# A change to a kernel

A Trainium2 kernel in Tile for eight cores. Each change is traced through the code before it is run; then its result is given, and at the end why.

## The inputs

From the reference program:

~~~python
D_MODEL = 2048
BATCH = 1
SEQ = 512
DEPTH = 2
N_MIXERS = 4
MIX_WIDTH = D_MODEL
GROUP_WIDTH = MIX_WIDTH // N_MIXERS
HEAD_DIM = 128
N_HEADS = GROUP_WIDTH // HEAD_DIM
GLA_DK = HEAD_DIM // 2
GLA_DV = HEAD_DIM
GLA_RANK = 16
GLA_GATE_NORM = 16.0
GLA_CHUNK = 64
SWA_KV_HEADS = N_HEADS // 2
SWA_WINDOW = 128
DIFF_DQK = HEAD_DIM // 2
DIFF_BLOCK = 128
GDN_CONV = 4
GDN_CHUNK = 64
NORM_EPS = 1e-6
PROJ_SIZES = (
    N_HEADS * GLA_DK, N_HEADS * GLA_DK, N_HEADS * GLA_DV, GLA_RANK, GROUP_WIDTH,
    N_HEADS * HEAD_DIM, SWA_KV_HEADS * HEAD_DIM, SWA_KV_HEADS * HEAD_DIM, GROUP_WIDTH,
    N_HEADS * 2 * DIFF_DQK, N_HEADS * 2 * DIFF_DQK, N_HEADS * HEAD_DIM, GROUP_WIDTH,
    3 * GROUP_WIDTH, N_HEADS, N_HEADS, GROUP_WIDTH,
)
PROJ_WIDTH = 7192
kernel_name = "hybrid_parallel_heads_gla_swa_diff_gdn"
_drawn_inputs = setup_float32
def setup_float32(seed: int = 0) -> dict:
    key = jax.random.key(0)
    ks = jax.random.split(key, 20)
    f32 = jnp.float32
    nrm = lambda k, shape: jax.random.normal(k, shape, f32)
    dt = jnp.exp(jax.random.uniform(ks[17], (DEPTH, N_HEADS), f32) * (math.log(0.1) - math.log(0.001)) + math.log(0.001))
    return {
        'x': nrm(ks[0], (BATCH, SEQ, D_MODEL)),
        'norm_g': 1.0 + 0.02 * nrm(ks[1], (DEPTH, D_MODEL)),
        'w_in': nrm(ks[2], (DEPTH, D_MODEL, PROJ_WIDTH)) * D_MODEL ** -0.5,
        'w_out': nrm(ks[3], (DEPTH, MIX_WIDTH, D_MODEL)) * MIX_WIDTH ** -0.5,
        'gla_w_lr2': nrm(ks[4], (DEPTH, GLA_RANK, N_HEADS * GLA_DK)) * GLA_RANK ** -0.5,
        'gla_b_lr2': 0.1 * nrm(ks[5], (DEPTH, N_HEADS * GLA_DK)),
        'gla_norm_g': 1.0 + 0.02 * nrm(ks[6], (DEPTH, GLA_DV)),
        'swa_q_norm_g': 1.0 + 0.02 * nrm(ks[7], (DEPTH, HEAD_DIM)),
        'swa_k_norm_g': 1.0 + 0.02 * nrm(ks[8], (DEPTH, HEAD_DIM)),
        'swa_sinks': nrm(ks[9], (DEPTH, N_HEADS)),
        'diff_q_norm_g': 1.0 + 0.02 * nrm(ks[10], (DEPTH, DIFF_DQK)),
        'diff_k_norm_g': 1.0 + 0.02 * nrm(ks[11], (DEPTH, DIFF_DQK)),
        'diff_lambda': 0.1 * nrm(ks[12], (DEPTH, 4, DIFF_DQK)),
        'diff_subln_g': 1.0 + 0.02 * nrm(ks[13], (DEPTH, HEAD_DIM)),
        'gdn_conv_w': nrm(ks[14], (DEPTH, GDN_CONV, 3 * GROUP_WIDTH)) * GDN_CONV ** -0.5,
        'gdn_A_log': jnp.log(jax.random.uniform(ks[15], (DEPTH, N_HEADS), f32, 1.0, 16.0)),
        'gdn_dt_bias': dt + jnp.log(-jnp.expm1(-dt)),
        'gdn_norm_g': 1.0 + 0.02 * nrm(ks[16], (DEPTH, HEAD_DIM)),
    }
def setup_float32(seed=0):
    import zlib
    import numpy as np
    out = dict(_drawn_inputs(seed))
    spreads = {}
    factors = {'gla_b_lr2': 3.2,
     'gla_norm_g': 6.782,
     'swa_q_norm_g': 8.0,
     'swa_k_norm_g': 8.0,
     'diff_q_norm_g': 8.0,
     'diff_k_norm_g': 8.0,
     'diff_lambda': 4.35,
     'diff_subln_g': 8.0,
     'gdn_norm_g': 7.168,
     'swa_sinks': 64.0}
    for name, (base, spread) in spreads.items():
        noise = np.random.default_rng([zlib.crc32(name.encode()), seed]).standard_normal(out[name].shape)
        drawn = base * np.exp(spread * noise) if base else spread * noise
        out[name] = __import__('jax').numpy.asarray(drawn.astype(out[name].dtype))
    for name, factor in factors.items():
        out[name] = (out[name] * factor).astype(out[name].dtype)
    return out
def setup_inputs():
    return {k: jnp.asarray(v).astype(jnp.bfloat16) for k, v in setup_float32(0).items()}
~~~

## The kernel

This version passes the check below. Parts that the changes do not touch are left out, as marked.

~~~python
import math
import numpy as np
import ml_dtypes
import concourse.bass as bass
from concourse import mybir
F32 = mybir.dt.float32
F16 = mybir.dt.float16
BF16 = mybir.dt.bfloat16
ACT = mybir.ActivationFunctionType
ALU = mybir.AluOpType
AX = mybir.AxisListType
EPS = 1e-6
D = 2048
T = 512
NT = 4
# ... lines 16 to 26 left out
def _consts():
# ... lines 28 to 45 left out
    c["c16"] = np.concatenate([ident, lv[0], lv[0].T] + [-m.T for m in lv[1:]] + [strict, upper, gmask], axis=1).astype(np.float16)
# ... lines 47 to 49 left out
    sb, sc = s[0::2], s[1::2]
# ... lines 51 to 63 left out
def kernel(tc, ins, outs):
    nc = tc.nc
    out = outs[0]
    x = ins["x"]
    w_in = ins["w_in"]
    w_out = ins["w_out"]
# ... lines 70 to 75 left out
    cst = es.enter_context(tc.sbuf_pool(name="cst", bufs=1))
    wp = es.enter_context(tc.sbuf_pool(name="wp", bufs=1))
    big = es.enter_context(tc.sbuf_pool(name="big", bufs=1))
    nc.scalar.preload_act_table_set("natural_log_exp_and_others")
    xg = [big.tile([128, 8, T], F16, name=f"xg{e}") for e in range(2)]
# ... lines 81 to 85 left out
    nc.scalar.dma_start(out=gr[:], in_=ins["norm_g"][:, :].rearrange("l (e p) -> (l e) p", p=128))
# ... lines 87 to 89 left out
    R = {}
    R["conv"] = rows
    for i in range(3):
        nc.gpsimd.dma_start(
            out=prm_r[rows:rows + 8, :],
            in_=ins["gdn_conv_w"].rearrange("l j c -> (l j) c")[:, bass.ds(h * 128 + i * 512, 128)],
# ... lines 96 to 101 left out
    id16 = c16[:, 0:128]
# ... lines 103 to 133 left out
    def load_w(l, a, b, after=None):
        for o, n, src in segs[a:b]:
            if after is not None:
# ... lines 137 to 146 left out
    for nm in ("gla_norm_g", "swa_q_norm_g", "swa_k_norm_g", "diff_subln_g", "gdn_norm_g"):
        nc.sync.dma_start(out=prm_r[rows:rows + 2, :], in_=ins[nm][:, :])
        R[nm] = rows
        rows += 2
    for nm in ("diff_q_norm_g", "diff_k_norm_g"):
        nc.sync.dma_start(out=prm_r[rows:rows + 2, 0:64], in_=ins[nm][:, :])
        R[nm] = rows
        rows += 2
    prm = cst.tile([128, 64], F32, name="prm")
    rstd = [cst.tile([128, NT], F32, name=f"rstd{l}") for l in range(2)]
    x1g = [cst.tile([128, T], F16, name=f"x1g{e}") for e in range(2)]
    x1r = [cst.tile([128, T], F16, name=f"x1r{e}") for e in range(2)]
# ... lines 159 to 162 left out
    nc.vector.memset(eps_c[:], EPS)
    def rsqrt_ln(dst, src):
        nc.scalar.activation(dst, src, ACT.Ln, bias=eps_c[:])
        nc.scalar.activation(dst, dst, ACT.Exp, scale=-0.5)
    nhalf = cst.tile([128, 8], F32, name="nhalf")
    nc.vector.memset(nhalf[:], -0.5)
    def rsqrt(dst, src, eps=EPS):
        n = dst.shape[1]
        if isinstance(eps, float):
            nc.vector.tensor_scalar(dst, src, eps, None, op0=ALU.add)
        else:
            nc.vector.tensor_tensor(dst, src, eps, op=ALU.add)
        nc.gpsimd.tensor_tensor(dst, dst, nhalf[:, 0:n], op=ALU.pow)
    incs = {}
    TH = [slice(0, 256), slice(256, 512)]
    def gather_send(l, cc, i):
        if i == 4:
            incs[l, 4] = cc.remote_dma_broadcast_einops(ssall[:], ssq[:], remote_sem=cc.sems[5 * l + 4], repeat="R p f -> S p R f")
        else:
            th, e = TH[i // 2], i % 2
            incs[l, i] = cc.remote_dma_broadcast_einops(xg[e][:, :, th], x1g[e][:, th], remote_sem=cc.sems[5 * l + i], repeat="R p f -> S p R f")
    def gather_recv(l, cc, sb):
        for i in range(4):
            cc.wait_inc(cc.sems[5 * l + i], incs[l, i], acquire=[xg[i % 2][:, :, TH[i // 2]]])
        cc.wait_inc(cc.sems[5 * l + 4], incs[l, 4], acquire=[ssall[:]])
        sst = sb.tile([128, NT], F32, name="sst")
        nc.vector.tensor_reduce(sst[:], ssall[:].rearrange("p r t -> p t r"), axis=AX.X, op=ALU.add)
        rsqrt(rstd[l][:], sst[:])
    ysend = [[cst.tile([128, T], F16, name=f"ysend_{e}") for e in range(3)]] * 2
    yall = [[big.tile([128, 8, T], F16, name=f"yall_{e}") for e in range(2)]] * 2
    skv = [big.tile([128, 8, T], F16, name=f"skv{l}") for l in range(2)]
    nc.vector.memset(ysend[0][2][:], 0.0)
# ... lines 195 to 197 left out
    for i, nm in enumerate(("swa_sinks", "gdn_A_log", "gdn_dt_bias")):
        nc.gpsimd.dma_start(out=hp[:, i, :, :], in_=ins[nm][:, :].flatten().partition_broadcast(128).rearrange("p (l f) -> p l f", l=2))
# ... lines 200 to 205 left out
    with tc.psum_pool(name="ps0", bufs=1) as ps0, tc.sbuf_pool(name="jk", bufs=2) as jk:
# ... lines 207 to 209 left out
        for e in range(2):
            tp = ps0.tile([128, NT, 128], BF16, name="xtp", bufs=2)
# ... lines 212 to 216 left out
            else:
                nc.scalar.activation(x1g[e][:], tpf, ACT.Copy, scale=goh[:, e:e + 1])
        for t in range(NT):
            junk = jk.tile([128, 256], BF16, name="junk")
            nc.scalar.activation(junk[:], xown[:, t, :], ACT.Square, scale=D ** -0.5, accum_out=ssq[:, t:t + 1])
    dqT = dkT = wlr = lam = hsel = WTl = None
    gsc = cst.tile([128, 3, 2], F32, name="gsc")
    def setup(cc, ps, sb, is_a):
        nonlocal dqT, dkT, wlr, lam, hsel, WTl
        warm = ps.tile([128, 512], F32, name="acc")
        for _ in range(40):
            nc.tensor.matmul(warm[:, 0:256], lhsT=x1g[1][:, 0:128], rhs=x1g[1][:, 0:256], start=True, stop=True)
        if is_a:
            load_w(0, 1, 3, after=x1g[1][:, 0:1])
        for t_, nm, a, b in ((c32, "c32", *((384, 642) if is_a else (0, 384))), (c16, "c16", 0, 128 if is_a else 1408)):
            nc.gpsimd.tensor_copy(t_[0:1, a:a + 1], x1g[1][0:1, 0:1])
            nc.sync.dma_start(out=t_[:, a:b], in_=C[nm][:, a:b])
# ... lines 234 to 240 left out
        if is_a:
            dqT = sb.tile([66, 2, T], F16, name="dqT")
            dkT = sb.tile([66, 2, T], F16, name="dkT")
# ... lines 244 to 246 left out
            nc.gpsimd.dma_start(out=wlr[0:16, :, :], in_=ins["gla_w_lr2"][:, :, bass.ds(h64, 64)].rearrange("l r c -> r l c"))
            nc.gpsimd.dma_start(out=wlr[16:17, :, :], in_=ins["gla_b_lr2"][:, bass.ds(h64, 64)].rearrange("l (o c) -> o l c", o=1))
            lamb = sb.tile([128, 2, 256], BF16, name="lamb")
            nc.gpsimd.dma_start(out=lamb[:], in_=ins["diff_lambda"][:, :, :].flatten().partition_broadcast(128).rearrange("p (l f) -> p l f", l=2))
# ... lines 251 to 255 left out
        if is_a:
# ... lines 257 to 261 left out
            nc.vector.tensor_reduce(lsum[:], ltmp[:], axis=AX.X, op=ALU.add)
# ... lines 263 to 265 left out
            for l in range(2):
                nc.vector.tensor_scalar(lam[:, l:l + 1], lam[:, l:l + 1], -lam_init[l], None, op0=ALU.add)
        else:
# ... lines 269 to 272 left out
            nc.vector.tensor_reduce(hsel[:].rearrange("p a b -> p (a b)"), tmp6[:].rearrange("p a b c -> p (a b) c"), axis=AX.X, op=ALU.add)
    lam_init = [0.8 - 0.6 * math.exp(-0.3 * l) for l in range(2)]
    def params(ps, is_a):
        pp = ps.tile([128, 128], BF16, name="sd")
        nc.tensor.transpose(pp[:], prm_r[:], idbf)
        nc.vector.tensor_copy(prm[:], pp[:, 0:64])
        if is_a:
            r0 = R["diff_q_norm_g"]
            nc.vector.tensor_scalar(gsc[:, 0, :], prm[:, r0:r0 + 2], 0.125, None, op0=ALU.mult)
            r0 = R["diff_subln_g"]
            for l in range(2):
                nc.vector.tensor_scalar(gsc[:, 2, l:l + 1], prm[:, r0 + l:r0 + l + 1], (1.0 - lam_init[l]) * 128 ** 0.5, None, op0=ALU.mult)
        else:
            r0 = R["swa_q_norm_g"]
            nc.vector.tensor_scalar(gsc[:, 1, :], prm[:, r0:r0 + 2], 128 ** -0.5, None, op0=ALU.mult)
    B4 = [128, NT, 128]
# ... lines 289 to 311 stand in the diff
        for a in range(0, NT, 2):
            for t in range(a, a + 2):
                s = slice(t * 128, (t + 1) * 128)
                nc.vector.scalar_tensor_tensor(y[:, s], po[:, s], rs[:, t:t + 1], zs[:, s], op0=ALU.mult, op1=ALU.mult)
                last = nc.tensor.transpose(yp[:, s], y[:, s], id16)
            s = slice(a * 128, (a + 2) * 128)
            if vec:
                nc.vector.tensor_scalar(dst[:, s], yp[:, s], gain, None, op0=ALU.mult)
            elif gain is None:
                nc.scalar.activation(dst[:, s], yp[:, s], ACT.Copy)
            else:
                nc.scalar.activation(dst[:, s], yp[:, s], ACT.Copy, scale=gain)
        return last
    class Gate:
# ... lines 326 to 334 stand in the diff
                for i, k in enumerate(KO):
# ... lines 336 to 351 stand in the diff
    def proj_nat(ps, l, c0, n):
        out_ = []
        for t0, nt in ((0, NT),) if n <= 128 else ((0, 3), (3, 1)):
            p = ps.tile([128, nt, n], F32, name="pj" if t0 == 0 else "sd")
            for t in range(nt):
                for i, k in enumerate(KO):
                    nc.tensor.matmul(p[:, t, :], lhsT=xk(k, t0 + t), rhs=W[l][:, k, c0:c0 + n], start=(i == 0), stop=(i == NK - 1))
            out_.append((t0, nt, p))
        return out_
    logs = []
    def make_half(sb, nm):
        half = sb.tile([128, 1], F32, name=nm + "half")
        nc.vector.memset(half[:], 0.5)
        for v in logs:
            nc.vector.scalar_tensor_tensor(half[:], v, 0.0, half[:], op0=ALU.mult, op1=ALU.add)
        logs.clear()
        hrs = sb.tile([128, NT], F32, name=nm + "hrs")
        return half, hrs
    def head_norm(sb, pieces, groups, rs_, rs2, nm, rsq=rsqrt):
        d = 128 // groups
        ss = sb.tile([128, NT, groups], F32, name="hss" + nm)
        if groups == 1:
            jnk = sb.tile([128, 128], BF16, name="fj", bufs=2)
            for t0, nt, p in pieces:
                for t in range(nt):
                    nc.scalar.activation(jnk[:], p[:, t, :], ACT.Square, scale=d ** -0.5, accum_out=ss[:, t0 + t, :])
        else:
            sq = sb.tile(B4, F32, name="hsq", bufs=1)
            for t0, nt, p in pieces:
                nc.scalar.activation(sq[:, t0:t0 + nt, :], p, ACT.Square, scale=d ** -0.5)
            nc.vector.tensor_reduce(ss[:], sq[:].rearrange("p t (g d) -> p t g d", g=groups), axis=AX.X, op=ALU.add)
        if rs_ is not None:
            nc.vector.tensor_tensor(ss[:], ss[:], bc(rs2, groups), op=ALU.mult)
        ssf = ss[:].rearrange("p t g -> p (t g)")
        rsq(ssf, ssf)
        if rsq is rsqrt_ln:
            logs.append(ssf[:, 0:1])
        if rs_ is not None:
            nc.vector.tensor_tensor(ss[:], ss[:], bc(rs_, groups), op=ALU.mult)
        xn = sb.tile(B4, F16, name="hxn" + nm)
        for t0, nt, p in pieces:
            if groups == 1:
                for t in range(nt):
                    nc.scalar.activation(xn[:, t0 + t, :], p[:, t, :], ACT.Copy, scale=ss[:, t0 + t, :])
            else:
                fl = "p t (g d) -> p (t g) d"
                nc.vector.tensor_tensor(xn[:].rearrange(fl, g=groups), p.rearrange(fl, g=groups), bc(ss[:].rearrange("p t g -> p (t g)"), d), op=ALU.mult)
        return xn
    def arm_a(l, ps, sb, send, recv):
# ... lines 401 to 403 left out
        (_, _, p), = proj_nat(ps, l, 0, 128)
        nc.vector.tensor_tensor(ysend[l][2][:].rearrange("p (t f) -> p t f", t=NT), p[:], bc(rs_[:]), op=ALU.mult)
        send(2)
# ... lines 407 to 413 left out
        for t0, nt, p in proj_nat(ps, l, 128, 144):
            ts_ = slice(t0, t0 + nt)
            nc.vector.tensor_tensor(lr[:, ts_, 0:16], p[:, :, 128:144], bc(rs_[:, ts_], 16), op=ALU.mult)
            nc.vector.tensor_tensor(qkg[:, ts_, :], p[:, :, 0:128], bc(rs_[:, ts_]), op=ALU.mult)
        load_w(l, 6, 7, after=lr[:, 0, 0:1])
        gq = gsc[0:64, 0, l:l + 1]
        gk = prm[0:64, R["diff_k_norm_g"] + l:R["diff_k_norm_g"] + l + 1]
        for c0, dst, g in ((400, dkT, gk), (528, dqT, gq)):
            (_, _, p), = proj_nat(ps, l, c0, 128)
            xn = head_norm(sb, [(0, NT, p[:])], 2, rs_[:], rs2[:], f"a{c0}", rsqrt_ln)
            tp = ps.tile([64, 2, T], F16, name="sd")
            for t in range(NT):
                for m in range(2):
                    nc.tensor.transpose(tp[:, m, t * 128:(t + 1) * 128], xn[:, t, m * 64:(m + 1) * 64], id16)
            if c0 == 528:
                nc.scalar.activation(dst[0:64, :, :], tp[:], ACT.Copy, scale=g)
            else:
                nc.vector.tensor_scalar(dst[0:64, :, :], tp[:], g, None, op0=ALU.mult)
        load_w(l, 7, 8, after=dkT[:, 0, 0:1])
        load_w(l, 8, 9, after=dqT[:, 0, 0:1])
        tp = ps.tile([17, T], BF16, name="mm")
        for t in range(NT):
            nc.tensor.transpose(tp[:, t * 128:(t + 1) * 128], lr[:, t, :], idbf)
        lrT = sb.tile([17, T], BF16, name="a_lrT")
        nc.vector.tensor_copy(lrT[:], tp[:])
        gp = ps.tile([128, NT, 64], F32, name="mm")
        for t in range(NT):
            nc.tensor.matmul(gp[:, t, :], lhsT=lrT[:, t * 128:(t + 1) * 128], rhs=wlr[:, l, :], start=True, stop=True)
        ga = sb.tile([128, NT, 64], F32, name="a_ga")
        nc.scalar.activation(ga[:], gp[:], ACT.Abs)
        nc.scalar.activation(ga[:], ga[:], ACT.Exp, scale=-1.0)
        nc.scalar.activation(ga[:], ga[:], ACT.Ln, bias=1.0)
# ... lines 446 to 451 stand in the diff
        dp = ps.tile([64, NT, 2], F32, name="mm")
        nc.tensor.matmul(bp[:, 0, :, :], lhsT=U64, rhs=g16[:], start=True, stop=True)
        nc.tensor.matmul(bp[:, 1, :, :], lhsT=blk64, rhs=g16[:], start=True, stop=True)
        for t in range(NT):
            nc.tensor.matmul(dp[:, t, :], lhsT=g16[:, t, :], rhs=blkc, start=True, stop=True)
        dch = sb.tile([64, NT * 2], F32, name="a_dch")
        nc.scalar.activation(dch[:], dp[:].rearrange("p a b -> p (a b)"), ACT.Exp)
        eb = sb.tile([128, NT, 64], F32, name="a_eb")
        enb = sb.tile([128, NT, 64], F32, name="a_enb")
        ekb = sb.tile([128, NT, 64], F32, name="a_ekb")
        nc.scalar.activation(eb[:], bp[:, 0, :, :], ACT.Exp)
        nc.scalar.activation(enb[:], bp[:, 0, :, :], ACT.Exp, scale=-1.0)
        bs = sb.tile([128, NT, 64], F32, name="a_bs")
        nc.vector.tensor_copy(bs[:], bp[:, 0, :, :])
        nc.vector.tensor_tensor(ekb[:], bp[:, 1, :, :], bs[:], op=ALU.subtract)
# ... lines 467 to 472 left out
        tp = ps.tile([64, 2, T], BF16, name="mm")
# ... lines 474 to 476 left out
        qkT = sb.tile([64, 2, T], BF16, name="a_qkT")
        nc.scalar.activation(qkT[:], tp[:], ACT.Copy)
        (_, _, p), = proj_nat(ps, l, 272, 128)
        nc.vector.tensor_tensor(vg[:], p[:], bc(rs_[:]), op=ALU.mult)
        load_w(l, 9, 10, after=vg[:, 0, 0:1])
        if l == 0:
            load_w(1, 0, 6, after=vg[:, 0, 0:1])
        nl = sb.tile([128, NT, 2], F32, name="a_l")
        il = sb.tile([128, NT, 2], F32, name="a_il")
        pts, P = [], []
        def scores(i):
            n = (i + 1) * 128
            for m in range(2):
                sp = ps.tile([128, 512], F32, name="sd")
                nc.tensor.matmul(sp[:, 0:n], lhsT=dqT[:, m, i * 128:(i + 1) * 128], rhs=dkT[:, m, 0:n], start=True, stop=False)
                nc.tensor.matmul(sp[:, i * 128:n], lhsT=idbf, rhs=cmask, start=False, stop=True)
                nmx = sb.tile([128, 1], F32, name="a_nmx", bufs=4)
                nc.vector.tensor_reduce(nmx[:], sp[:, 0:n], axis=AX.X, op=ALU.max, negate=True)
                pe = sb.tile([128, 512], F16, name="a_P", bufs=4)
                nc.scalar.activation(pe[:, 0:n], sp[:, 0:n], ACT.Exp, bias=nmx[:], accum_out=nl[:, i, m:m + 1])
                P.append(pe)
        def weights(i):
            n = (i + 1) * 128
            cc = sb.tile([128, 1], F32, name="a_cc", bufs=4)
            nc.vector.reciprocal(il[:, i, :], nl[:, i, :])
            nc.vector.scalar_tensor_tensor(cc[:], nl[:, i, 0:1], il[:, i, 1:2], lam[:, l:l + 1], op0=ALU.mult, op1=ALU.mult)
            pw = sb.tile([128, 512], F16, name="a_pw", bufs=2)
            lastw = nc.vector.scalar_tensor_tensor(pw[:, 0:n], P[2 * i + 1][:, 0:n], cc[:], P[2 * i][:, 0:n], op0=ALU.mult, op1=ALU.add)
            tp = ps.tile([128, 512], F16, name="sd" if i > 1 else "mm")
            for j in range(i + 1):
                nc.tensor.transpose(tp[:, j * 128:(j + 1) * 128], pw[:, j * 128:(j + 1) * 128], id16)
            pt = sb.tile([128, 512], F16, name=f"a_pt{i}")
            nc.scalar.activation(pt[:, 0:n], tp[:, 0:n], ACT.Copy)
            pts.append(pt)
            if i == 0:
                load_wo(l, pt[:, 0:1])
            return lastw
        ap_ = ps.tile(B4, F32, name="mm")
        for t in range(NT):
            s = slice(t * 128, (t + 1) * 128)
# ... lines 517 to 528 left out
        for n in range(7):
            nc.vector.scalar_tensor_tensor(S[:, n + 1, :], S[:, n, :], dch[:, n:n + 1], ups[n % 2][:, n // 2, :], op0=ALU.mult, op1=ALU.add)
        nc.scalar.activation(Sb[:], S[:], ACT.Copy)
        scores(0)
        for i in range(NT):
            if i == 2:
                with tc.issue_after(lasta.ins):
                    scores(3)
            elif i < 2:
                scores(i + 1)
            lastw = weights(i)
            if i == 0:
                (_, _, p), = proj_nat(ps, l, 784, 128)
                zsg = gate_in(sb, p, hrs, "ag")
            if i == 1:
                po2 = ps.tile(B4, F32, name="mm")
                for t in range(NT):
                    nc.tensor.matmul(po2[:, t, :], lhsT=aT[:, t, :], rhs=vg[:, t, :], start=True, stop=False)
# ... lines 547 to 561 stand in the diff
        with tc.issue_after(z0.ins):
# ... lines 563 to 590 stand in the diff
        rs2 = sb.tile([128, NT], F32, name="rs2")
        nc.vector.tensor_tensor(rs2[:], rs_[:], rs_[:], op=ALU.mult)
        dg = sb.tile(B4, F32, name="b_t2", bufs=1)
        for t in range(NT):
            nc.vector.tensor_scalar(dg[:, t, :], id32, rs_[:, t:t + 1], None, op0=ALU.mult)
        def gdn_proj(i):
            p = ps.tile([128, 512], F32, name="pj")
            c0 = (272, 0, 400)[i]
            for th in TH if i == 1 else (slice(0, T),):
                for j, k in enumerate(KO):
                    nc.tensor.matmul(p[:, th], lhsT=W[l][:, k, c0:c0 + 128], rhs=xg[k % 2][:, k // 2, th], start=(j == 0), stop=(j == NK - 1))
            return p
        def gdn_in(p, i, pt, after=None):
            ct = sb.tile([128, 516], F16, name="b_ct", bufs=2)
            nc.vector.memset(ct[:, 0:3], 0.0)
            if after is None:
                nc.vector.tensor_tensor(ct[:, 3:515], p[:], rbs[:], op=ALU.mult)
            else:
                one = sb.tile([128, 1], F32, name=f"b_one{i}")
                nc.vector.tensor_scalar(one[:], after, 0.0, 1.0, op0=ALU.mult, op1=ALU.add)
# ... lines 611 to 615 left out
            th = sb.tile(B4, F16, name="th")
            thf = th[:].rearrange("p a b -> p (a b)")
            nc.scalar.activation(thf, cp[:], ACT.Tanh, scale=half[:])
            s_ = sb.tile(B4, F16, name=f"b_s{i}")
            nc.vector.scalar_tensor_tensor(s_[:].rearrange("p a b -> p (a b)"), thf, 1.0, cp[:], op0=ALU.add, op1=ALU.mult)
            return s_
        p = ps.tile([128, NT, 8], F32, name="sd")
# ... lines 623 to 627 left out
        load_w(l, 5, 6, after=ba[:, 0, 0:1])
# ... lines 629 to 632 left out
        for i in (1, 0, 2):
            for j in range(4):
                c = R["conv"] + i * 8 + l * 4 + j
                nc.vector.tensor_scalar(dw[:, i, j, :], id16, prm[:, c:c + 1], None, op0=ALU.mult)
# ... lines 637 to 642 left out
        nc.vector.tensor_reduce(ab[:].rearrange("p a t -> p t a"), ba[:].rearrange("p t (a c) -> p t a c", a=2), axis=AX.X, op=ALU.add)
        beta = sb.tile([128, NT], F32, name="b_beta")
        nc.scalar.activation(beta[:], ab[:, 0, :], ACT.Exp, scale=-1.0)
        nc.vector.tensor_scalar(beta[:], beta[:], 1.0, None, op0=ALU.add)
        nc.vector.reciprocal(beta[:], beta[:])
        xa = sb.tile([128, NT], F32, name="b_xa")
        sa = sb.tile([128, NT], F32, name="b_sa")
        nc.vector.tensor_scalar(xa[:], ab[:, 1, :], hsel[:, 2, l:l + 1], None, op0=ALU.add)
        nc.scalar.activation(sa[:], xa[:], ACT.Abs)
        nc.scalar.activation(sa[:], sa[:], ACT.Exp, scale=-1.0)
        nc.scalar.activation(sa[:], sa[:], ACT.Ln, bias=1.0)
        logs.append(sa[:, 0:1])
        half, hrs = make_half(sb, "b_")
        nc.vector.tensor_scalar(hrs[:], rs_[:], half[:], None, op0=ALU.mult)
        tl = sb.tile([128, 1], F32, name="b_tl")
        nc.scalar.activation(tl[:], half[:], ACT.Tanh)
        nc.vector.scalar_tensor_tensor(sa[:], xa[:], 0.0, sa[:], op0=ALU.max, op1=ALU.add)
# ... lines 660 to 663 left out
        gq = gsc[:, 1, l:l + 1]
        gk = prm[:, R["swa_k_norm_g"] + l:R["swa_k_norm_g"] + l + 1]
        def swa_T(xn, dst, g):
            tp = ps.tile([128, T], F16, name="sd")
            for t in range(NT):
                nc.tensor.transpose(tp[:, t * 128:(t + 1) * 128], xn[:, t, :], id16)
            nc.scalar.activation(dst[:], tp[:], ACT.Copy, scale=g)
        sqT = sb.tile([128, T], F16, name="b_sqT")
        skT = sb.tile([128, T], F16, name="b_skT")
        gb = sb.tile(B4, F32, name="b_t2", bufs=1)
# ... lines 674 to 686 left out
        x1 = sb.tile(B4, F32, name="hsq", bufs=1)
# ... lines 688 to 691 left out
        E = sb.tile(B4, F16, name="b_E")
        nc.scalar.activation(E[:], x1[:], ACT.Exp, scale=-1.0)
        sk = gdn_in(pk, 1, "mm")
        load_w(l, 6, 7, after=sk[:, 0, 0:1])
        send(2)
        Es = sb.tile(B4, F16, name="b_DB")
        DT = sb.tile(B4, F16, name="b_DT")
        nc.vector.tensor_tensor(Es[:], E[:], strict16, op=ALU.mult)
        nc.gpsimd.tensor_tensor(DT[:], E[:], upper16, op=ALU.mult)
        def raw_T(s_, nm, pt):
            tp = ps.tile([128, T], F16, name=pt)
            for t in range(NT):
                nc.tensor.transpose(tp[:, t * 128:(t + 1) * 128], s_[:, t, :], id16)
            sT = sb.tile([128, 512], F16, name="b_T" + nm)
            nc.scalar.activation(sT[:], tp[:], ACT.Copy)
            return sT
        kT = raw_T(sk, "k", "mm")
        rk = sb.tile([128, NT], F32, name="b_rk")
        r2 = sb.tile([128, 2, NT], F32, name="b_r2")
        jnk = sb.tile([128, 128], BF16, name="fj", bufs=2)
        jn2 = sb.tile([128, 128], BF16, name="fj2", bufs=1)
        for t in range(NT):
            if t % 2 == 0:
                nc.scalar.activation(jnk[:], sk[:, t, :], ACT.Square, accum_out=rk[:, t:t + 1])
            else:
                nc.vector.scalar_tensor_tensor(jn2[:], sk[:, t, :], 1.0, sk[:, t, :], op0=ALU.mult, op1=ALU.mult, accum_out=rk[:, t:t + 1])
        nc.vector.tensor_scalar(rk[:], rk[:], 4 * EPS, None, op0=ALU.add)
        nc.vector.reciprocal(r2[:, 0, :], rk[:])
        nc.vector.tensor_tensor(r2[:, 1, :], r2[:, 0, :], beta[:], op=ALU.mult)
        G = ps.tile(B4, F32, name="mm")
        for n in range(NT):
            s = slice(n * 128, (n + 1) * 128)
            nc.tensor.matmul(G[:, n, :], lhsT=kT[:, s], rhs=kT[:, s], start=True, stop=True)
        M = sb.tile(B4, F16, name="b_M")
        for n in range(NT):
            nc.vector.scalar_tensor_tensor(M[:, n, :], G[:, n, :], r2[:, 1, n:n + 1], Es[:, n, :], op0=ALU.mult, op1=ALU.mult)
        br = sb.tile([128, NT], F32, name="b_br")
        rsqrt(br[:], rk[:], 0.0)
        nc.gpsimd.tensor_tensor(br[:], br[:], beta[:], op=ALU.mult)
        (_, _, pq), = proj_nat(ps, l, 128, 128)
        sxq = head_norm(sb, [(0, NT, pq[:])], 1, rs_[:], rs2[:], "bq")
        swa_T(sxq, sqT, gq)
        load_w(l, 7, 8, after=M[:, 0, 0:1])
        sv_ = gdn_in(gdn_proj(2), 2, "sd", r2[:, 1, 0:1])
        kvl = sb.tile([128, 2, T], F16, name="b_kvl")
# ... lines 737 to 741 left out
        C0 = sb.tile(B4, F16, name="b_C", bufs=2)
        nc.vector.tensor_tensor(C0[:], M[:], lmask0, op=ALU.mult)
        wt = ps.tile(B4, F32, name="mm")
        for n in range(NT):
            nc.tensor.matmul(wt[:, n, :], lhsT=M[:, n, :], rhs=id16, start=True, stop=True)
        C0T = sb.tile(B4, F16, name="b_C", bufs=2)
# ... lines 748 to 752 left out
        for lv in range(1, 7):
# ... lines 754 to 767 left out
            if lv < 6:
                zz = ps.tile(B4, F32, name="mm")
                for n in range(NT):
                    nc.tensor.matmul(chunk(zz[:], n, 0), lhsT=id16, rhs=chunk(Tn[:], n, 0), start=True, stop=False)
                    nc.tensor.matmul(chunk(zz[:], n, 0), lhsT=WT[:, n, :], rhs=chunk(Tn[:], n, 0), start=False, stop=True)
            nc.vector.tensor_tensor(blocks(TT[:], 1), blocks(TT[:], 1), blocks(zT[:], 1), op=ALU.add)
# ... lines 774 to 785 left out
        for n in range(NT):
            nc.scalar.activation(rhs[:, n, 128:256], sk[:, n, :], ACT.Copy, scale=be[:, n:n + 1])
            nc.scalar.activation(kend[:, n, :], sk[:, n, :], ACT.Copy, scale=ex[:, 2, n:n + 1])
# ... lines 789 to 791 left out
        nl = sb.tile([128, NT], F32, name="b_nl")
# ... lines 793 to 795 left out
        for hf in range(2):
            sp = ps.tile([128, 2, 256], F32, name="sd")
# ... lines 798 to 804 left out
            s2 = slice(2 * hf, 2 * hf + 2)
            nc.vector.tensor_reduce(mx[:, s2], sp[:], axis=AX.X, op=ALU.max)
            nc.vector.tensor_scalar(nmx[:, s2], mx[:, s2], sink, -1.0, op0=ALU.max, op1=ALU.mult)
            pe = sb.tile([128, 2, 256], F16, name="b_P", bufs=1)
            tp = ps.tile([128, 2, 256], F16, name="sd")
            for c in range(2):
                i = 2 * hf + c
                nc.scalar.activation(pe[:, c, :], sp[:, c, :], ACT.Exp, bias=nmx[:, i:i + 1], accum_out=nl[:, i:i + 1])
                for j in range(2):
                    nc.tensor.transpose(tp[:, c, j * 128:(j + 1) * 128], pe[:, c, j * 128:(j + 1) * 128], id16)
            pt = sb.tile([128, 2, 256], F16, name="b_pt", bufs=1)
            nc.scalar.activation(pt[:], tp[:], ACT.Copy)
            for c in range(2):
                i = 2 * hf + c
                for j in range(1 if i == 0 else 0, 2):
                    nc.tensor.matmul(pw_[:, i * 128:(i + 1) * 128], lhsT=pt[:, c, j * 128:(j + 1) * 128], rhs=sv[:, i - 1 + j, :], start=(j == 0 or i == 0), stop=(j == 1))
        nc.scalar.activation(es_[:], nmx[:], ACT.Exp, bias=sink)
        nc.vector.tensor_tensor(nl[:], nl[:], es_[:], op=ALU.add)
        nc.vector.reciprocal(nl[:], nl[:])
        nc.vector.tensor_tensor(nl[:], nl[:], hrs[:], op=ALU.mult)
        (_, _, p), = proj_nat(ps, l, 528, 128)
# ... lines 826 to 837 stand in the diff
            nc.gpsimd.tensor_scalar(dgq[:, n, :], id16, ex[:, 0, n:n + 1], None, op0=ALU.mult)
        qkp = ps.tile(B4, F32, name="sd")
        for n in range(NT):
            s = slice(n * 128, (n + 1) * 128)
            nc.tensor.matmul(qkp[:, n, :], lhsT=kT[:, s], rhs=qT[:, s], start=True, stop=True)
        qkT = sb.tile(B4, F16, name="b_qkT")
        nc.vector.tensor_tensor(qkT[:], qkp[:], DT[:], op=ALU.mult)
        u = sb.tile(B4, F16, name="b_u")
        nw = sb.tile(B4, F16, name="b_nw")
        for hf in range(2):
            uw = ps.tile([128, 2, 256], F32, name="mm")
            for c in range(2):
                n = hf * 2 + c
                nc.tensor.matmul(uw[:, c, :], lhsT=TT[:, n, :], rhs=rhs[:, n, :], start=True, stop=True)
            nc.vector.tensor_copy(u[:, hf * 2:hf * 2 + 2, :], uw[:, :, 0:128])
            nc.scalar.activation(nw[:, hf * 2:hf * 2 + 2, :], uw[:, :, 128:256], ACT.Copy, scale=-1.0)
# ... lines 854 to 859 left out
        for n in (1, 2):
            nc.vector.scalar_tensor_tensor(AT[:, n - 1, :], id32, ex[:, 1, n:n + 1], ap_[:, n - 1, :], op0=ALU.mult, op1=ALU.add)
# ... lines 862 to 865 left out
                nc.tensor.matmul(sp[:], lhsT=AT[:, n - 1, :], rhs=S[:, n - 1, :], start=True, stop=False)
            nc.tensor.matmul(sp[:], lhsT=kend[:, n, :], rhs=u[:, n, :], start=(n == 0), stop=True)
            nc.vector.tensor_copy(S[:, n, :], sp[:])
        qp = ps.tile(B4, F32, name="mm")
        for n in range(1, NT):
            nc.tensor.matmul(qp[:, n, :], lhsT=sq_[:, n, :], rhs=dgq[:, n, :], start=True, stop=False)
            nc.tensor.matmul(qp[:, n, :], lhsT=nw[:, n, :], rhs=qkT[:, n, :], start=False, stop=True)
        QT = sb.tile(B4, F16, name="b_QT")
        nc.scalar.activation(QT[:, 1:4, :], qp[:, 1:4, :], ACT.Copy)
        po = ps.tile([128, 512], F32, name="mm")
        for n in range(NT):
            s = slice(n * 128, (n + 1) * 128)
            nc.tensor.matmul(po[:, s], lhsT=qkT[:, n, :], rhs=u[:, n, :], start=True, stop=(n == 0))
            if n > 0:
                nc.tensor.matmul(po[:, s], lhsT=QT[:, n, :], rhs=S[:, n - 1, :], start=False, stop=True)
        gt = Gate(l, ps, sb, 656, hrs)
# ... lines 882 to 902 stand in the diff
        sqs = []
        for a in range(2):
            th = TH[a]
            for i in (2 * a, 2 * a + 1):
                e = i % 2
                for m in range(8):
                    nc.tensor.matmul(pe_[i][:], lhsT=WO[0][:, m, e * 128:(e + 1) * 128], rhs=yall[0][0][:, m, th], start=(m == 0), stop=False)
                for t in range(2):
                    nc.tensor.matmul(pe_[i][:, t * 128:(t + 1) * 128], lhsT=xown[:, i // 2 * 2 + t, e * 128:(e + 1) * 128], rhs=idbf, start=False, stop=False)
            for e in range(2):
                p = pe_[2 * a + e]
                for m in range(8):
                    nc.tensor.matmul(p[:], lhsT=WO[0][:, 8 + m, e * 128:(e + 1) * 128], rhs=yall[0][1][:, m, th], start=False, stop=(m == 7))
                nc.scalar.activation(x1g[e][:, th], p[:], ACT.Copy, scale=goh[:, 2 + e:3 + e])
                gather_send(1, cc, 2 * a + e)
                sq = sb.tile([128, 256], BF16, name=f"osq{a}{e}")
                lastq = nc.scalar.activation(sq[:], p[:], ACT.Square, scale=D ** -0.5)
                nc.vector.tensor_copy(x1r[e][:, th], p[:])
# ... lines 921 to 927 left out
        with tc.issue_after(lastq.ins):
            nc.scalar.preload_act_table_set("natural_log_exp_and_others")
        warm = ps.tile([128, 512], F32, name="acc")
        for _ in range(8):
            nc.tensor.matmul(warm[:], lhsT=x1g[1][:, 0:128], rhs=x1g[1][:], start=True, stop=True)
        gather_recv(1, cc, sb)
    def out_proj1(cc, ps, sb):
        pt_ = [ps.tile([128, 256], F32, name=nm) for nm in (("sd", "sd", "sd", "pj") if ps.bufs["sd"] == 3 else ("sd", "sd", "acc", "pj"))]
        for a in range(2):
            for t in (2 * a, 2 * a + 1):
# ... lines 938 to 940 left out
                for e in range(2):
                    nc.tensor.matmul(p[:, e * 128:(e + 1) * 128], lhsT=x1r[e][:, t * 128:(t + 1) * 128], rhs=id16, start=False, stop=False)
            for t in (2 * a, 2 * a + 1):
# ... lines 944 to 947 left out
                incs["f", t] = cc.remote_dma_broadcast_einops(fin[t], fo[t][:], remote_sem=cc.sems[18 + t], repeat="R p f -> S p R f")
    def core(cc, ps, sb, arm):
        setup(cc, ps, sb, arm is arm_a)
        for l in range(2):
            pcs = [(yall[l][0][:], ysend[l][0][:]), (yall[l][1][:, :, TH[0]], ysend[l][1][:, TH[0]]), (skv[l][:], ysend[l][2][:]), (yall[l][1][:, :, TH[1]], ysend[l][1][:, TH[1]])]
            def send(e, l=l, pcs=pcs):
                incs["y", l, e] = cc.remote_dma_broadcast_einops(*pcs[e], remote_sem=cc.sems[10 + 4 * l + e], repeat="R p f -> S p R f")
            def recv(e, l=l, pcs=pcs):
                cc.wait_inc(cc.sems[10 + 4 * l + e], incs["y", l, e], acquire=[pcs[e][0]])
            arm(l, ps, sb, send, recv)
# ... lines 958 to 962 left out
    with tc.If(pid < 4) as cmp:
        with tc.psum_pool(name="pa", bufs=2) as ps, tc.sbuf_pool(name="sa", bufs=1) as sb:
            core(cc, _Ps(ps, {"pj": 2, "mm": 2, "sd": 3, "acc": 1}), sb, arm_a)
    with cmp.Else():
        with tc.psum_pool(name="pb", bufs=2) as ps, tc.sbuf_pool(name="sb", bufs=1) as sb:
            core(cc, _Ps(ps, {"pj": 2, "mm": 3, "sd": 2, "acc": 1}), sb, arm_b)
# ... lines 969 to 974 left out
class _Ps:
    def __init__(self, pool, bufs):
        self.pool = pool
        self.bufs = bufs
    def tile(self, shape, dt, name):
        return self.pool.tile(shape, dt, name=name, bufs=self.bufs[name])
~~~

## The check

Each version is built for the chip and then run in the instruction-level simulator with its race detector on. The run must end, and the outputs must be finite and agree with the reference within bounds. A version can fail by a data race, a semaphore race, a deadlock, NaN or inf, wrong values, a read of memory that it has not written, or a refusal by the build. The simulator fills memory that was never written with NaN and refuses most reads of bytes that still belong to an earlier tile. Tile gives a tile its slot at its first write; tiles of one tag take their slots in the order in which the code first writes them, while other ready work may be reordered; a deadlock over slots is found when the kernel is built.

## Change 1, to the kernel above

~~~diff
--- before.py
+++ after.py
@@ -289,23 +289,27 @@
     def bc(v, n=128):
         return v.unsqueeze(2).broadcast_to([128, v.shape[1], n])
     def gate_in(pool, p, hrs, nm):
-        th = pool.tile([128, T], F16, name="th")
         zs = pool.tile([128, T], F32, name="zs" + nm)
-        for a in range(0, NT, 2):
-            for t in range(a, a + 2):
-                nc.scalar.activation(th[:, t * 128:(t + 1) * 128], p[:, t, :], ACT.Tanh, scale=hrs[:, t:t + 1])
-            s = slice(a * 128, (a + 2) * 128)
-            nc.vector.scalar_tensor_tensor(zs[:, s], th[:, s], 1.0, p[:, a:a + 2, :].rearrange("p a b -> p (a b)"), op0=ALU.add, op1=ALU.mult)
+        ths = [pool.tile([128, 256], F16, name=f"th{a}") for a in range(2)]
+        for t in range(NT):
+            nc.scalar.activation(ths[t // 2][:, t % 2 * 128:t % 2 * 128 + 128], p[:, t, :], ACT.Tanh, scale=hrs[:, t:t + 1])
+        for a in range(2):
+            nc.vector.scalar_tensor_tensor(zs[:, TH[a]], ths[a][:], 1.0, p[:, 2 * a:2 * a + 2, :].rearrange("p a b -> p (a b)"), op0=ALU.add, op1=ALU.mult)
         return zs
-    def finish_rs(sb, po, hrs, tag, eps=EPS):
-        ss = sb.tile([128, NT], F32, name="fss" + tag)
-        jnk = sb.tile([128, 128], BF16, name="fj", bufs=2)
-        for t in range(NT):
-            last = nc.scalar.activation(jnk[:], po[:, t * 128:(t + 1) * 128], ACT.Square, scale=128 ** -0.5, accum_out=ss[:, t:t + 1])
-        rs = sb.tile([128, NT], F32, name="frs" + tag)
-        rsqrt(rs[:], ss[:], eps)
-        nc.vector.tensor_tensor(rs[:], rs[:], hrs, op=ALU.mult)
-        return rs, last
+    def inverse_hrs(sb, hrs, nm):
+        ihr = sb.tile([128, 2, NT], F32, name=nm + "ihr")
+        nc.vector.reciprocal(ihr[:, 0, :], hrs[:])
+        nc.vector.tensor_tensor(ihr[:, 1, :], ihr[:, 0, :], ihr[:, 0, :], op=ALU.mult)
+        return ihr
+    def row_factors(sb, po, ihr, ieps, nm, a=None):
+        ss = sb.tile([128, NT if a is None else 2], F32, name=f"rf{nm}{a}")
+        t0 = 0 if a is None else 2 * a
+        n = ss.shape[1]
+        for t in range(n):
+            jnk = sb.tile([128, 128], BF16, name="fj", bufs=4)
+            last = nc.scalar.activation(jnk[:], po[:, (t0 + t) * 128:(t0 + t + 1) * 128], ACT.Square, scale=ihr[:, 0, t0 + t:t0 + t + 1], accum_out=ss[:, t:t + 1])
+        rsqrt(ss[:], ss[:], ieps[:, t0:t0 + n])
+        return ss, last
     def gate(sb, ps, po, rs, zs, gain, dst, tag, pt="mm", vec=False):
         y = sb.tile([128, T], F16, name="fy", bufs=1)
         yp = ps.tile([128, T], F16, name=pt)
@@ -326,9 +330,9 @@
         def __init__(self, l, ps, sb, c0, hrs):
             self.l, self.ps, self.c0, self.hrs = l, ps, c0, hrs
             self.pz = [None, None]
-            self.th = sb.tile([128, T], F16, name="th")
-            self.zs = sb.tile([128, T], F32, name="gzs")
-            self.y = sb.tile([128, T], F16, name="gy")
+            self.th = [sb.tile([128, 256], F16, name=f"th{a}") for a in range(2)]
+            self.zs = [sb.tile([128, 256], F32, name=f"gzs{a}") for a in range(2)]
+            self.y = [sb.tile([128, 256], F16, name=f"gy{a}") for a in range(2)]
         def proj(self, a):
             self.pz[a] = self.ps.tile([128, 2, 128], F32, name="pj")
             for t in range(2):
@@ -336,16 +340,16 @@
                     last = nc.tensor.matmul(self.pz[a][:, t, :], lhsT=xk(k, 2 * a + t), rhs=W[self.l][:, k, self.c0:self.c0 + 128], start=(i == 0), stop=(i == NK - 1))
             return last
         def z(self, a):
-            for t in (2 * a, 2 * a + 1):
-                s = slice(t * 128, (t + 1) * 128)
-                nc.scalar.activation(self.th[:, s], self.pz[a][:, t % 2, :], ACT.Tanh, scale=self.hrs[:, t:t + 1])
-                nc.vector.scalar_tensor_tensor(self.zs[:, s], self.th[:, s], 1.0, self.pz[a][:, t % 2, :], op0=ALU.add, op1=ALU.mult)
+            for t in range(2):
+                nc.scalar.activation(self.th[a][:, t * 128:(t + 1) * 128], self.pz[a][:, t, :], ACT.Tanh, scale=self.hrs[:, 2 * a + t:2 * a + t + 1])
+            nc.vector.scalar_tensor_tensor(self.zs[a][:], self.th[a][:], 1.0, self.pz[a][:].rearrange("p a b -> p (a b)"), op0=ALU.add, op1=ALU.mult)
         def out(self, a, po, rs, gain, dst, yp):
-            for t in (2 * a, 2 * a + 1):
-                s = slice(t * 128, (t + 1) * 128)
-                nc.vector.scalar_tensor_tensor(self.y[:, s], po[:, s], rs[:, t:t + 1], self.zs[:, s], op0=ALU.mult, op1=ALU.mult)
-                nc.tensor.transpose(yp[:, s], self.y[:, s], id16)
+            for t in range(2):
+                s = slice((2 * a + t) * 128, (2 * a + t + 1) * 128)
+                last = nc.vector.scalar_tensor_tensor(self.y[a][:, t * 128:t * 128 + 128], po[:, s], rs[:, t:t + 1], self.zs[a][:, t * 128:t * 128 + 128], op0=ALU.mult, op1=ALU.mult)
+                nc.tensor.transpose(yp[:, s], self.y[a][:, t * 128:t * 128 + 128], id16)
             nc.scalar.activation(dst[:, TH[a]], yp[:, TH[a]], ACT.Copy, scale=gain)
+            return last
     def xk(k, t):
         return xg[k % 2][:, k // 2, t * 128:(t + 1) * 128]
     KO = [0, 2, 4, 6, 8, 10, 12, 14, 1, 3, 5, 7, 9, 11, 13, 15]
@@ -446,6 +450,12 @@
         logs.append(ga[:, 0, 0:1])
         half, hrs = make_half(sb, "a_")
         nc.vector.tensor_scalar(hrs[:], rs_[:], half[:], None, op0=ALU.mult)
+        ihr = inverse_hrs(sb, hrs, "a_")
+        ih2 = sb.tile([128, 3, NT], F32, name="a_ih2")
+        nc.gpsimd.tensor_scalar(ih2[:, 0, :], ihr[:, 1, :], 128 * EPS, None, op0=ALU.mult)
+        ihg = sb.tile([128, 1, NT], F32, name="a_ihg")
+        nc.gpsimd.tensor_scalar(ihg[:, 0, :], ihr[:, 0, :], 128 ** -0.5, None, op0=ALU.mult)
+        nc.gpsimd.tensor_scalar(ih2[:, 1, :], ihr[:, 1, :], EPS, None, op0=ALU.mult)
         g16 = sb.tile([128, NT, 64], F32, name="a_g16")
         nc.vector.scalar_tensor_tensor(g16[:], gp[:], 0.0, ga[:], op0=ALU.min, op1=ALU.subtract)
         bp = ps.tile([128, 2, NT, 64], F32, name="mm")
@@ -547,15 +557,16 @@
                     for c in range(2):
                         nc.tensor.matmul(po2[c * 64:(c + 1) * 64, t, :], lhsT=qkT[:, 0, t * 128 + c * 64:t * 128 + c * 64 + 64], rhs=Sb[:, 2 * t + c, :], start=False, stop=True)
                 po2 = po2[:].rearrange("p a b -> p (a b)")
-                rsg, lasta = finish_rs(sb, po2, hrs[:], "ag")
+                rsg, lasta = row_factors(sb, po2, ihg, ih2[:, 1, :], "ag")
         (_, _, p), = proj_nat(ps, l, 656, 128)
         vd = sb.tile(B4, F16, name="a_vd")
         with tc.issue_after(lastw.ins):
             nc.vector.tensor_tensor(vd[:], p[:], bc(rs_[:]), op=ALU.mult)
         po = ps.tile([128, 512], F32, name="acc")
-        fs = sb.tile([128, NT], F32, name="a_fs")
-        ih = sb.tile([128, NT], F32, name="a_ih")
-        nc.vector.tensor_tensor(ih[:], il[:, :, 0], hrs[:], op=ALU.mult)
+        gate(sb, ps, po2, rsg[:], zsg, prm[:, R["gla_norm_g"] + l:R["gla_norm_g"] + l + 1], ysend[l][0][:], "ag")
+        send(0)
+        nc.gpsimd.tensor_tensor(ih2[:, 2, :], nl[:, :, 0], nl[:, :, 0], op=ALU.mult)
+        nc.gpsimd.tensor_tensor(ih2[:, 2, :], ih2[:, 2, :], ih2[:, 0, :], op=ALU.mult)
         gt = Gate(l, ps, sb, 912, hrs)
         z0 = gt.proj(0)
         gt.z(0)
@@ -563,28 +574,15 @@
             for i in range(NT):
                 for j in range(i + 1):
                     pv = nc.tensor.matmul(po[:, i * 128:(i + 1) * 128], lhsT=pts[i][:, j * 128:(j + 1) * 128], rhs=vd[:, j, :], start=(j == 0), stop=(j == i))
-        for a in range(2):
-            for i in (2 * a, 2 * a + 1):
-                jnk = sb.tile([128, 128], BF16, name="fj", bufs=2)
-                nc.scalar.activation(jnk[:], po[:, i * 128:(i + 1) * 128], ACT.Square, scale=il[:, i, 0:1], accum_out=fs[:, i:i + 1])
-            if a == 0:
-                with tc.issue_after(lastw.ins), tc.issue_after(pv.ins):
-                    lg = gate(sb, ps, po2, rsg[:], zsg, prm[:, R["gla_norm_g"] + l:R["gla_norm_g"] + l + 1], ysend[l][0][:], "ag", vec=True)
-                send(0)
-            f2 = fs[:, 2 * a:2 * a + 2]
-            rsqrt(f2, f2, 128 * EPS)
-            nc.vector.tensor_tensor(f2, f2, ih[:, 2 * a:2 * a + 2], op=ALU.mult)
-        with tc.issue_after(lg.ins):
+        with tc.issue_after(pv.ins):
             z1 = gt.proj(1)
+        fs = [row_factors(sb, po, ihr, ih2[:, 2, :], "ad", a)[0] for a in range(2)]
         yp = ps.tile([128, T], F16, name="mm")
         with tc.issue_after(z1.ins):
-            gt.out(0, po, fs, gsc[:, 2, l:l + 1], ysend[l][1], yp)
+            gt.out(0, po, fs[0], gsc[:, 2, l:l + 1], ysend[l][1], yp)
             send(1)
             gt.z(1)
-            warm = ps.tile([128, 512], F32, name="sd")
-            for _ in range(5):
-                nc.tensor.matmul(warm[:], lhsT=gt.th[:, 256:384], rhs=pts[3][:], start=True, stop=True)
-            gt.out(1, po, fs, gsc[:, 2, l:l + 1], ysend[l][1], yp)
+            gt.out(1, po, fs[1], gsc[:, 2, l:l + 1], ysend[l][1], yp)
             send(3)
     def arm_b(l, ps, sb, send, recv):
         rs_ = rstd[l]
@@ -826,12 +824,15 @@
         szs = gate_in(sb, p, hrs, "bs")
         gate(sb, ps, pw_, nl[:], szs, None, ysend[l][0][:], "bs", "sd")
         send(0)
+        ihr = inverse_hrs(sb, hrs, "b_")
         sq_ = gdn_in(gdn_proj(0), 0, "sd", M[:, 0, 0:1])
         qeps = sb.tile([128, NT], F32, name="b_qeps")
         jnk = sb.tile([128, 128], BF16, name="fj", bufs=2)
         for t in range(NT):
             nc.scalar.activation(jnk[:], sq_[:, t, :], ACT.Square, accum_out=qeps[:, t:t + 1])
-        nc.vector.tensor_scalar(qeps[:], qeps[:], 4 * EPS, 128 * EPS, op0=ALU.add, op1=ALU.mult)
+        nc.vector.scalar_tensor_tensor(qeps[:], qeps[:], 4 * EPS, ihr[:, 1, :], op0=ALU.add, op1=ALU.mult)
+        nc.gpsimd.tensor_scalar(qeps[:], qeps[:], 128 * EPS, None, op0=ALU.mult)
+        nc.gpsimd.tensor_scalar(ihr[:, 0, :], ihr[:, 0, :], 128 ** -0.5, None, op0=ALU.mult)
         qT = raw_T(sq_, "q", "sd")
         dgq = sb.tile(B4, F16, name="b_dgq")
         for n in range(NT):
@@ -882,21 +883,13 @@
         for a in range(2):
             gt.proj(a)
             gt.z(a)
-        ss = sb.tile([128, NT], F32, name="fss")
-        rs = sb.tile([128, NT], F32, name="frs")
         yp = ps.tile([128, T], F16, name="mm")
         warm = ps.tile([128, 512], F32, name="acc")
-        for a in range(2):
-            s2 = slice(2 * a, 2 * a + 2)
-            for t in (2 * a, 2 * a + 1):
-                jnk = sb.tile([128, 128], BF16, name="fj", bufs=2)
-                nc.scalar.activation(jnk[:], po[:, t * 128:(t + 1) * 128], ACT.Square, scale=128 ** -0.5, accum_out=ss[:, t:t + 1])
-            rsqrt(rs[:, s2], ss[:, s2], qeps[:, s2])
-            nc.vector.tensor_tensor(rs[:, s2], rs[:, s2], hrs[:, s2], op=ALU.mult)
+        rs = [row_factors(sb, po, ihr, qeps, "bd", a)[0] for a in range(2)]
         for a in range(2):
             for _ in range(3):
                 nc.tensor.matmul(warm[:], lhsT=S[:, 2, :], rhs=xg[0][:, 0, :], start=True, stop=True)
-            gt.out(a, po, rs, prm[:, R["gdn_norm_g"] + l:R["gdn_norm_g"] + l + 1], ysend[l][1], yp)
+            gt.out(a, po, rs[a], prm[:, R["gdn_norm_g"] + l:R["gdn_norm_g"] + l + 1], ysend[l][1], yp)
             send(1 + 2 * a)
     def out_proj0(cc, ps, sb):
         pe_ = [ps.tile([128, 256], F32, name=nm) for nm in (("sd", "sd", "sd", "pj") if ps.bufs["sd"] == 3 else ("sd", "sd", "acc", "pj"))]
~~~

### Trace

1. Hunks in order.
- `gate_in`: tag `th` becomes `th0`/`th1`, each [128,256] F16; four Tanh come first, then two vector ops.
- `finish_rs` is replaced by `inverse_hrs` (`ihr` [128,2,4] F32) and `row_factors` (`rf…` tiles, `fj` with bufs=4).
- `Gate`: `th`, `gzs`, `gy` split into halves; `z` uses one vector op per half; `out` indexes `rs` by 0..1.
- arm_a, after `hrs`: `a_ihr`, `a_ih2` [128,3,4], `a_ihg`, with GpSimd scalings.
- arm_a, after weights: `rsg` from `row_factors`; `gate` and `send(0)` move before `Gate`; `fs`, `ih` and the `sd` warm-up tile go; order edges change.
- arm_b: `b_ihr`, `qeps` rescaled, `rs` from `row_factors`.

2. Is the algebra the same for GLA? The old factor is hrs/sqrt(mean + EPS), where mean is the sum of po²/128. `hrs` is `rs_` times 0.5, positive, so the factor equals 1/sqrt(sum(po·ihr·128^-0.5)² + EPS·ihr²). `ihg` holds `ihr[:, 0, :]` times `128 ** -0.5`, and `ih2[:, 1, :]` holds `ihr[:, 1, :]` times EPS, where slot 1 is the square of slot 0. The call passes `ihg, ih2[:, 1, :]`. Equal.

3. For diff attention the old value is rsqrt(sum(po·il)² + 128·EPS)·il·hrs. Dividing inside the root by il²·hrs² gives sum(po·ihr)² + 128·EPS·nl²·ihr². The new Square scale is `ihr[:, 0, …]`, unscaled in arm_a because `ihg` is a separate tile. `ih2[:, 2, :]` is nl·nl times `ih2[:, 0, :]` = 128·EPS·ihr². The gain `gsc[:, 2]` already carries `128 ** 0.5`, unchanged. All four columns of `nl[:, :, 0]` are written: `scores(0)`, then 1, 2 in trips 0 and 1, then 3 in trip 2, before the GpSimd read in code order. Equal again.

4. For GDN, the old qeps is (sum + 4·EPS)·128·EPS, with the result multiplied by `hrs`. The new `scalar_tensor_tensor` forms (sum + 4·EPS)·ihr², then GpSimd multiplies by 128·EPS. `ihr[:, 0, :]` is scaled in place by `128 ** -0.5`. Could slot 1 see the scaled value? It was formed in `inverse_hrs` earlier in code; Tile's tracked write-after-read edge keeps the GpSimd write behind that vector read. Squares read the scaled slot, as needed.

5. Index shapes. For `a=1`, `t0 = 2` and `n = ss.shape[1] = 2`: po columns 256..383 and 384..511, scales 2 and 3, `ss` columns 0 and 1, eps `[:, 2:4]`. `rsqrt` receives an AP, takes its `tensor_tensor` branch, and `nhalf[:, 0:2]` fits. `Gate.out(1)` reads `rs[:, 0:1]` and `rs[:, 1:2]` of `fs[1]`, matching, and `yp` at 256..511. With `a=None`, n is 4 and `gate` reads `rs[:, t:t + 1]` for t 0..3. Tags `rfagNone`, `rfad0`, `rfad1`, `rfbd0`, `rfbd1` do not collide.

6. Operand rules. Every added GpSimd op touches `ihr`, `ih2`, `ihg`, `nl`, `qeps`, all SBUF tiles; the Trainium skill's PSUM page bars GpSimd only from PSUM. The new vector op in `Gate.z` has one PSUM input, `pz[a]`, with `th` in SBUF; likewise `out` has `po` in PSUM with `zs` in SBUF. Both stay within one PSUM tensor input. All tiles start at partition 0, so quadrants agree.

7. GpSimd writes `ih2[:, 2, :]` and then reads it in the next GpSimd op. Is that exposed? Each Q7 core owns the same partitions in both ops, and Tile emits the dependencies besides. The chain vector → GpSimd → ScalarE (`ihg` as scale pointer) is also tracked on tiles. None is left unordered.

8. Tags `th0`/`th1`, one slot each. In arm_a, `gate_in` writes and its vector ops read; `Gate.z(0)` then writes the next `th0`, `z(1)` the next `th1`. In arm_b `gate_in` for `bs` precedes `Gate` in code, and `gdn_in` keeps its own `th`. Each old tile's last reader needs only its own `zs` and PSUM input, so release does not wait on the later tile. `gzs0/1` and `gy0/1` are first written in order 0, 1; next layer's copies wait on finished gates.

9. PSUM in arm_a, `pj` with two slots: p(784), p(656), proj(0), proj(1). Slot of 784 frees after `gate_in`; slot of 656 after `vd`, which sits behind `lastw`. proj(0) takes the first, proj(1) the other. The edges are z0 → pv → z1 → transposes of `gt.out`, all on TensorE. Does anything before z1 need `gt.out`? pv needs `pts`, `vd`, `po`; z1 needs `vd` read or `z(0)` done. No cycle.

10. `mm` has two slots: the tps of weights(0) and weights(1) free at their copies; `po2` takes one; `gate`'s `yp` the other; the last `yp` waits for `po2` or that `yp`. `gate` needs `rsg`, `zsg`, `fy`, none behind the last `yp`. The removed `sd` tile only relieves pressure. The dropped edge `lg` merely ordered proj(1) after `gate`'s transposes; data needs none of it, since `ysend[l][0]` is tracked by tile.

11. Earlier `send(0)`: could layer 1's data overwrite a peer's `yall[0]` while layer 0 still reads it? `zsg` needs all of `xg`, acquired by `gather_recv(1)` from all four pieces; each peer's piece is sent after its matmuls over `yall`, and the last pieces follow both token halves. Send order stays 2, 0, 1, 3 on distinct semaphores, so no count changes.

12. `fj` in arm_b is asked for with bufs=2 in `head_norm` and `qeps`, and bufs=4 in `row_factors`. Can the slots run dry? The junk tile has one writer and no reader, so two or four slots both release. Whether the builder objects to differing counts under one tag is not printed; this stays an open risk. arm_a has only the bufs=4 use in the printed path.

13. First writes: `ss` columns come from accum_out for each t before `rsqrt`; `hrs` is filled by `tensor_scalar` before either `inverse_hrs`. `half` is 0.5 plus zero, so the reciprocal is finite. Arguments to pow are positive, as each carries a positive eps term; nl is at least 1 by its max shift. Removed names `finish_rs`, `a_fs`, `a_ih`, `fss`, `frs` have no printed use left. Growth is `th0`/`th1` in arm_b (1024 bytes), 512 bytes of `fj` and small vectors; no total can be formed.

14. The riskiest access is the half-indexed `rs[:, t:t + 1]` in `Gate.out`, closed by `ss` being two columns wide with `t0 = 2 * a`. The algebra, slots and orders close. The mixed bufs on `fj` is the remaining doubt, without a printed line to make it a fault. The forecast is that the version passes.

Verdict before the run: it passes the check (chance of passing: 77 in 100).

### Result

The version was refused by the build.

~~~text
AssertionError: In a pool, same tags must have the same bufs, align_bytes and offset, but bufs 4 != 2 or align_bytes 32 != 32 or offset None != None for fj
~~~

## Trying a fix

Step 12 left this open. The message's 4 is `bufs=4` for `fj` in the new `row_factors`; its 2 is `bufs=2` in `head_norm` and arm_b's own junk tiles, same pool. Lowering the newcomer's count to 2 agrees with every printed use; the per-square tiles and split factors stay.

~~~diff
--- before.py
+++ after.py
@@ -307,5 +307,5 @@
         n = ss.shape[1]
         for t in range(n):
-            jnk = sb.tile([128, 128], BF16, name="fj", bufs=4)
+            jnk = sb.tile([128, 128], BF16, name="fj", bufs=2)
             last = nc.scalar.activation(jnk[:], po[:, (t0 + t) * 128:(t0 + t + 1) * 128], ACT.Square, scale=ihr[:, 0, t0 + t:t0 + t + 1], accum_out=ss[:, t:t + 1])
         rsqrt(ss[:], ss[:], ieps[:, t0:t0 + n])
~~~

Every printed `fj` tile now asks for two slots, so the assertion has nothing left to compare unequal. A junk tile is written once and never read, so two slots rotate without a cycle, and the space falls back by 512 bytes. What the refusal may have hidden is the extra `th0`/`th1` space in arm_b, a slot cycle around the moved `gate`, or a left-out use of a removed name. The printed orders and algebra close, so passing is likely. Chance of passing: 82 in 100.

The patched version passed the check.

The pass confirms that one count for `fj` lets the build through; the patched version was not run on a chip. The patch cures the fault and gives up two of the four slots that `row_factors` asked for. Raising the other three requests to 4 is another place to mend. The forecast's "A junk tile is written once" is false: `head_norm` and the `qeps` block each write one `jnk` four times.

## Why change 1 failed

Within one pool, the requests for one tag share one set of slots, so they have to name the same `bufs`; the build's own assertion states this rule. Before the change every printed `fj` request, the one in `finish_rs` included, asked for two, and that kept the tag consistent. `core` hands one `sb` pool to the whole arm, helpers included.

On a chip. The build refuses this version, so no program exists and nothing reaches a chip.

The trace in hindsight. Step 12 found the place, then left it as an open risk because whether the builder objects "is not printed". It answered only whether slots could run dry and did not work out whether one tag can have two slot counts. Tiles of one tag share `bufs` slots, which leaves no single count for such a tag. Step 14 then ranked the half-indexed `rs` read as the riskiest access, although the mixed count is met first, while the kernel is built.

Step 12's list also omits the third `bufs=2` request, the one beside `jn2` in the `rk` block. Its statement that the junk tile has one writer holds only in `row_factors`: in `head_norm` and beside `qeps` one `jnk` tile is requested before the loop and takes four writes. None of these tiles is read, so the release it argues for is not affected.

Step 13 gives 512 bytes of growth for `fj`: two more slots of 128 BF16 columns are 512 bytes per partition, so that figure holds for the change, and the patched version takes that growth back.

To carry over. When a change adds a request for a tag, or alters `bufs`, `align_bytes` or `offset` on one, list every request for that tag reaching the same pool, helper functions included, and check that all give the same values; here the builder refused `bufs` 4 against 2.
